# A change to a kernel

A Trainium2 kernel in raw Bass. Each change is traced through the code before it is run; then its result is given, and at the end why.

## The inputs

From the reference program:

~~~python
D_MODEL = 1024
BATCH = 1
SEQ = 256
DEPTH = 1
NSA_WIDTH = D_MODEL // 2
POOL_WIDTH = D_MODEL // 4
SGU_WIDTH = D_MODEL // 4
MIX_WIDTH = NSA_WIDTH + POOL_WIDTH + SGU_WIDTH
NSA_HEADS = 8
NSA_KV_GROUPS = 2
HEADS_PER_GROUP = NSA_HEADS // NSA_KV_GROUPS
HEAD_DIM = NSA_WIDTH // NSA_HEADS
KV_WIDTH = NSA_KV_GROUPS * HEAD_DIM
GATE_WIDTH = NSA_HEADS * 3
CMP_STRIDE = 16
CMP_LEN = 2 * CMP_STRIDE
CMP_HIDDEN = 2 * HEAD_DIM
SEL_BLOCK = 64
SEL_TOPK = 16
N_LOCAL_SEL = 2
SEL_RATIO = SEL_BLOCK // CMP_STRIDE
SEL_AGG = (1.0, 2.0, 2.0, 2.0, 1.0)
FORCE_SCORE = 1e9
WINDOW = 512
Q_BLOCK = 128
REL_BUCKETS = 32
REL_MAX_DIST = 1024
POOL_WINDOWS = (2, 4, 8, 16)
POOL_GROUPS = len(POOL_WINDOWS)
POOL_CH = POOL_WIDTH // POOL_GROUPS
SGU_GROUPS = 4
SGU_CH = SGU_WIDTH // SGU_GROUPS
SGU_CHUNK = 128
IN_WIDTHS = (NSA_WIDTH, KV_WIDTH, KV_WIDTH, KV_WIDTH, KV_WIDTH, KV_WIDTH, KV_WIDTH,
             GATE_WIDTH, POOL_WIDTH, SGU_WIDTH, SGU_WIDTH)
MEM_LEN = 256
def setup_inputs(seed=0):
    out = dict(first_inputs(seed))
    for name, value in second_inputs(seed + 1).items():
        if name != "x":
            out[name + "_2"] = value
    return out
def setup_inputs(seed=0):
    import zlib
    import numpy as np
    out = dict(_drawn_inputs(seed))
    spreads = {}
    factors = {'cmp_b1': 8.0,
     'cmp_b2': 8.0,
     'sgu_norm_b': 8.0,
     'conv_b': 6.794,
     'norm_mix_2': 5.807,
     'gdn_norm_2': 8.0,
     'dsa_q_norm_2': 8.0,
     'dsa_k_norm_2': 8.0,
     'conv_dw_b_2': 8.0,
     'conv_ln_g_2': 64.0,
     'conv_ln_b_2': 43.938,
     'norm_mem_2': 8.0,
     'norm_cross_2': 8.0,
     'xa_q_norm_2': 8.0,
     'xa_k_norm_2': 8.0,
     'norm_mlp_2': 15.185}
    for name, (base, spread) in spreads.items():
        noise = np.random.default_rng([zlib.crc32(name.encode()), seed]).standard_normal(out[name].shape)
        drawn = base * np.exp(spread * noise) if base else spread * noise
        out[name] = __import__('jax').numpy.asarray(drawn.astype(out[name].dtype))
    for name, factor in factors.items():
        out[name] = (out[name] * factor).astype(out[name].dtype)
    return out
~~~

## The kernel

This version passes the check below. Parts that the changes do not touch are left out, as marked.

~~~python
from contextlib import ExitStack
import numpy as np
import concourse.bass as bass
from concourse import mybir
F32 = mybir.dt.float32
F32R = mybir.dt.float32r
ALU = mybir.AluOpType
ACT = mybir.ActivationFunctionType
AX = mybir.AxisListType.X
P = 128
SEQ = 256
TT = SEQ // P
D = 1024
KD = D // P
# ... lines 15 to 27 left out
FFN = ((11 * D // 4) // 128) * 128
FFN_PAIRS = FFN // P
# ... lines 30 to 41 left out
MLP_UNITS = 4 * D // 256
# ... lines 43 to 52 left out
    at, out = 0, {}
# ... lines 54 to 132 left out
def plan():
    tiles = []
# ... lines 135 to 137 left out
    tiles.extend((n,) for n in ("q0", "q1", "bias_row", "kcvc", "kskw", "vsvw", "gates_parts", "pool", "gates", "u"))
    norm("memkv")
    tiles.extend((("cmp_parts",), ("cmp_h",), ("v",), ("cmp_kv",)))
    for t in range(TT):
        tiles.append(("mk", t))
        tiles.extend(("cmp_s", t, g) for g in range(GROUPS))
    tiles.extend((("pool_out",), ("sgu_out",)))
    tiles.extend(("cmp_pT", t) for t in range(TT))
    tiles.extend(("pT", t, h) for h in range(HEADS) for t in range(TT))
    tiles.append(("mk", 2))
    norm("mem")
    tiles.append(("mk", 3))
    tiles.extend(("mq", c) for c in range(3))
    norm("mem2")
    tiles.extend(("ms", t, 0) for t in range(TT))
    tiles.append(("mq", 3))
    tiles.extend(("mpT", t, 0) for t in range(TT))
    tiles.extend(("ms", t, 1) for t in range(TT))
    tiles.extend(("mo", c) for c in range(2))
    tiles.extend(("mpT", t, 1) for t in range(TT))
    tiles.extend(("mo", c) for c in range(2, 4))
# ... lines 159 to 165 stand in the diff
    tiles.extend((n,) for n in ("ug0", "ug1", "cq", "ck", "ab_parts", "dq", "dqi", "dk", "abw", "ab"))
    tiles.extend((("qkv", 0), ("qkv", 1), ("dr", 0), ("dr", 1), ("ga", 0), ("ga", 1), ("cols",)))
    tiles.extend(("qkv", i) for i in range(2, 6))
    tiles.extend((("row_sum", "all"), ("z", 0), ("br", 0), ("br", 1), ("z", 1)))
    tiles.extend((("kk", 0), ("kk", 1), ("ln_var",), ("qk", 0), ("qk", 1)))
    tiles.extend(("y", 0, t) for t in range(TT))
    for level in range(LEVELS):
        for t in range(TT):
            if level < LEVELS - 1:
                tiles.append(("y", level + 1, t))
            tiles.append(("w", level, t))
    tiles.extend((n, t) for n in ("gu", "gw") for t in range(TT))
    for n in range(NCHUNK):
        if n:
            tiles.append(("ws", n))
        if n < NCHUNK - 1:
            tiles.append(("kv", n))
        tiles.append(("go", n))
        if n == 0:
            tiles.append(("do",))
        elif n == 2:
            tiles.extend(("row_all", "xk", i) for i in range(2))
    tiles.extend((("row_sum", "o"), ("row_all", "o", 0), ("row_all", "o", 1)))
    norm("cross")
    tiles.extend((("xq", 0), ("xq_head", 2), ("xs", 0, 0), ("xs", 1, 0), ("xq", 1)))
# ... lines 191 to 197 stand in the diff
    units += [("up", 0), ("xk", 0), ("xk", 1)]
    for j in range(FFN_PAIRS + DOWN_LAG):
        if 0 < j < FFN_PAIRS:
            units.append(("up", j))
        if j >= DOWN_LAG and j % 2 == 1:
            units.append(("down", (j - DOWN_LAG) // 2))
    units += ["ug0", ("xv", 0), ("xv", 1), "ug1", "cq", "ck", "ab"] + [("qkv", i) for i in range(6)] + [("z", 0), ("z", 1)]
    units += [("out2", i) for i in MIX_ORDER]
    units += [("xq", 0), ("xq", 1), ("xwo", 0), ("xwo", 1)]
    for j in range(MLP_UNITS + MLP_LAG):
        if j < MLP_UNITS:
            units.append(("m1", j))
        if j >= MLP_LAG:
            units.append(("m2", j - MLP_LAG))
# ... lines 212 to 217 left out
def block_kernel(nc, a, out):
    ctx = ExitStack()
    with ctx:
        def sb(name, shape):
            return ctx.enter_context(nc.sbuf_tensor(name, shape, F32))
        def sem(name):
            return ctx.enter_context(nc.semaphore(name))
# ... lines 225 to 250 left out
        def cut(at, *shape):
            n = int(np.prod(shape))
            assert at + n <= ARENA
            v = arena[:, at:at + n]
            if len(shape) == 1:
                return v
            names = "abcd"[:len(shape)]
            return v.rearrange(f"p ({' '.join(names)}) -> p {' '.join(names)}", **dict(zip(names, shape)))
# ... lines 259 to 269 left out
        tiles, units, fills = plan()
        TILE = {n: i for i, n in enumerate(tiles)}
        UNIT = {n: i for i, n in enumerate(units)}
        FILL = {n: i for i, n in enumerate(fills)}
        tile_full = sem("tile_full")
# ... lines 275 to 279 left out
        def bank(name):
            return banks[TILE[name] % NB]
        def full(name):
            return tile_full, TILE[name] + 1
        def drained(name):
            return tile_read[TILE[name] % NB], TILE[name] // NB + 1
        def reader(name):
            return tile_read[TILE[name] % NB]
# ... lines 288 to 300 left out
        SPLIT = {u: i for i, u in enumerate(split_units)}
        high_ready = sem("weights_high_ready")
        low_ready = sem("weights_low_ready")
# ... lines 304 to 315 left out
        low_drains.update({("mix", "wo", c): lambda c=c: drained(("mo", c)) for c in range(4)})
        low_drains.update({("mix", "xwo", c): lambda c=c: drained(("xo", c)) for c in range(2)})
# ... lines 318 to 320 left out
        last_down = SPLIT[("down", FFN_PAIRS // 2 - 1)]
        def upto(name):
            return sum(u in SPLIT for u in units[:UNIT[name] + 1]) - 1
        def ffn_ahead(j):
            return 2 if j < 4 else 3
        def before(name):
            return upto(name) - 1 if name in UNIT else -1
        def split_weights(name, *shape):
            names = "abcd"[:len(shape)]
            return slot_of(name).rearrange(
                f"p s ({' '.join(names)}) -> p s {' '.join(names)}", **dict(zip(names, shape)))
# ... lines 332 to 396 left out
        conv_norm = sem("ln_normed")
        conv_mix = sem("conv_mix_ready")
# ... lines 399 to 404 stand in the diff
        toeplitz = cut(1024, HEADS, SEQ)
        pairs = cut(3072, 2, GROUPS, SEQ)
# ... lines 407 to 422 left out
        probs = [[cut(8704 + (2048 if t else 0) + HEAD_ORDER.index(h) * (512 if t else 256), 2, P * (t + 1)) for h in range(HEADS)]
# ... lines 424 to 437 left out
        mprobs = [cut(2048 + 1024 * t, MEM_HEADS, SEQ) for t in range(TT)]
        mprobsT = cut(24576, MEM_HEADS, TT, SEQ)
# ... lines 440 to 445 stand in the diff
        act_s = {"mix": (cut_split(12800, KD, SEQ), cut_split(24576, KD, SEQ)),
                 "memkv": (xn_split[:, :].rearrange("p (k t) -> p k t", k=KD), cut_split(3072, KD, SEQ)),
                 "mix2": (cut_split(24576, KD, SEQ), cut_split(7168, KD, SEQ))}
        act_s.update({stage: (at_rest[:, 0], at_rest[:, 1]) for stage in
                      ("out", "mem", "wo", "ffn", "out2", "cross", "xwo", "mlp")})
        tail_s = cut_split(24576, 2, 2, 2, SEQ)
        def mix_part(product, p, c):
            if product in ("out", "out2") and c >= 2:
                return tail_s[:, p, c - 2]
            return act_s[product][p][:, 2 * c:2 * c + 2, :]
        slot_of_unit, held_before, in_slot = {}, {}, {}
        phases = ((SPLIT_INPUTS, (None, 20480, 8704, None, 20480, None, 20480)), (("mk", "mv"), (None, 20480)),
                  (("out", "mq", "wo", "up", "down"), (None, 20480, 12288, 8192)),
                  (SPLIT_INPUTS_2 + ("qkv", "z"), (20480, None)),
                  (("out2", "xq", "xwo", "m1", "m2"), (None, 12352, 20480, 8192)))
        for kinds, slots in phases:
            phase_units = [u for u in split_units if (u if isinstance(u, str) else u[0]) in kinds]
# ... lines 463 to 516 left out
        xqT = cut(0, XA_HEADS, SEQ)
        xq_sq = cut(1024, XA_HEADS, SEQ)
        xprobs = [cut(2048 + 1024 * t, XA_HEADS, SEQ) for t in range(TT)]
# ... lines 520 to 526 stand in the diff
        root_rows = cut(17984, 2, SEQ)
        ROOTS = {"all": (conc("root_scale"), conc("root_bias"), root_rows[:, 0, :]),
                 "o": (1.0 / P, eps_col(EPS), root_rows[:, 1, :])}
# ... lines 530 to 532 left out
            return stats[:, c:c + 1]
        hT_free = {"mix": None, "memkv": full(("gates_parts",)), "mem": acc_filled(("mv", 3)), "mem2": acc_filled(("out", 3)), "ffn": full(("mk", 3)),
                   "mix2": None, "cross": full(("ab_parts",)), "mlp": full(("xq", 1))}
# ... lines 536 to 549 stand in the diff
            if u in LAST_OF_UNIT:
                continue
            product = u[0]
            if last_unit[product] == u:
                LAST_OF_UNIT[u] = acc_filled((product, 3))
            else:
                spent += 1
                SPENT[u] = spent
                LAST_OF_UNIT[u] = (unit_spent, spent)
# ... lines 559 to 602 left out
        def _(sp):
            def load(u):
                i = UNIT[u]
                if i >= RING:
                    held = units[i - RING]
                    sp.wait_ge(*((low_ready, SPLIT[held] + 1) if held in SPLIT else LAST_OF_UNIT[held]))
# ... lines 609 to 630 left out
        def _(pool):
            chain = [0]
            def link(ins):
                chain[0] += 1
                ins.then_inc(pool_chain, 1)
                pool.wait_ge(pool_chain, chain[0])
# ... lines 637 to 679 left out
            for t in range(TT):
# ... lines 681 to 683 left out
                pool.tensor_tensor(v_n[:, t, :], v_n[:, t, :], parc("sgu_b"), ALU.add).then_inc(sgu_normed, 1)
# ... lines 685 to 747 left out
        def _(act):
            chain = [0]
            def link(ins):
                chain[0] += 1
                ins.then_inc(act_chain, 1)
                act.wait_ge(act_chain, chain[0])
            def square(name, views):
# ... lines 755 to 759 left out
                elif name[0] in ("ffn", "mix2"):
                    spare = xn[:, name[1], :]
                for j, v in enumerate(views):
                    ins = act.activation(spare[:, 0:v.shape[-1]], v, ACT.Square, accum_out=stat(name, j))
                    if j < len(views) - 1:
                        link(ins)
                ins.then_inc(squares, 1)
            def drain(name, dst, src, func=ACT.Copy, **kw):
                act.wait_ge(*full(name))
                return act.activation(dst, src, func, **kw)
            split_done = [0]
            def high_parts(last):
                while split_done[0] < min(last + 1, len(split_units)):
                    i = split_done[0]
                    u = split_units[i]
                    act.wait_ge(*loaded(u))
                    if held_before[u] is not None:
                        act.wait_ge(*LAST_OF_UNIT[held_before[u]])
                    act.activation(slot_of(u)[:, 0, :], weights(u, 2048), ACT.Copy).then_inc(high_ready, 1)
                    split_done[0] += 1
            def high_rows(stage):
                for t in range(TT):
                    for half in range(2):
                        act.wait_ge(*drained(("normT", stage, t, half)))
                        act.activation(act_s[stage][0][:, 4 * half:4 * half + 4, P * t:P * t + P],
                                       norm_target.get(stage, hT)[:, 4 * half:4 * half + 4, P * t:P * t + P], ACT.Copy
# ... lines 786 to 792 left out
            def halves(name):
                return bank(name)[:, :].rearrange("p (c t) -> p c t", c=2)
            for i in range(2):
                name = (f"q{i}",)
                drain(name, qT[:, 2 * i:2 * i + 2, :], halves(name), scale=DK ** -0.5).then_inc(reader(name), 1)
                high_parts(upto("kskw") + i)
            drain(("kcvc",), kcvcT, halves(("kcvc",))).then_inc(reader(("kcvc",)), 1)
# ... lines 800 to 807 left out
            drain(("kskw",), keysT, halves(("kskw",))).then_inc(reader(("kskw",)), 1)
            high_parts(upto("u"))
            drain(("vsvw",), values.rearrange("p j t d -> p t j d"),
                  bank(("vsvw",))[:, :].rearrange("p (t j d) -> p t j d", t=TT, j=2)).then_inc(reader(("vsvw",)), 1)
            drain(("gates_parts",), gate_parts, bank(("gates_parts",))[:, 0:SEQ]).then_inc(reader(("gates_parts",)), 1)
            high_parts(upto("v"))
            drain(("gates",), gates.rearrange("p t h b -> p t (h b)"),
# ... lines 815 to 818 left out
            drain(("pool",), pool_a[:, :, 16:272], halves(("pool",))).then_inc(reader(("pool",)), 1)
            drain(("u",), uT, halves(("u",)), ACT.Gelu_apprx_tanh).then_inc(reader(("u",)), 1)
            high_parts(upto(("mk", 0)))
            drain(("cmp_parts",), cmp_parts, bank(("cmp_parts",))[:, 0:2 * P].rearrange("p (v d) -> p v d", v=2)
# ... lines 823 to 830 left out
            drain(("v",), v_g, halves(("v",)), ACT.Gelu_apprx_tanh).then_inc(reader(("v",)), 1)
# ... lines 832 to 841 left out
            for t in range(TT):
                head_exps(t, 0, HEADS // 2)
                high_parts(upto(("mv", 0)) + t)
                drain(("mk", t), kmT[:, 2 * t:2 * t + 2, :], halves(("mk", t))).then_inc(reader(("mk", t)), 1)
# ... lines 846 to 849 left out
            for t in range(TT):
                for half in range(2):
                    f = ("mv", 2 * t + half)
                    act.wait_ge(*acc_filled(f))
                    act.activation(vm[:, t, 512 * half:512 * half + 512], acc(f)[:, :], ACT.Copy).then_inc(acc_read, 1)
            def high_mix(product, c, src, ready=None):
                if ready is not None:
                    act.wait_ge(*ready)
                act.activation(mix_part(product, 0, c), src, ACT.Copy).then_inc(acts_high, 1)
# ... lines 859 to 877 left out
            def drain_keys(c):
                drain(("mk", c), kmT[:, 2 * c:2 * c + 2, :], halves(("mk", c))).then_inc(reader(("mk", c)), 1)
# ... lines 880 to 885 left out
            def drain_queries(c):
                drain(("mq", c), qmT[:, 2 * c:2 * c + 2, :], halves(("mq", c)), scale=MEM_DIM ** -0.5).then_inc(reader(("mq", c)), 1)
            for c in range(3):
# ... lines 889 to 896 left out
                elif c == 1:
                    high_parts(upto(("wo", 0)))
                    for t in range(TT):
                        act.wait_ge(rstd_ready, STATI[("mem2", t)] + 1)
                        act.activation(xn[:, t, :], xn[:, t, :], ACT.Copy, scale=stat(("mem2", t))).then_inc(normed, 1)
# ... lines 902 to 912 left out
            for c in range(4):
                high_mix("wo", c, halves(("mo", c)), full(("mo", c)))
            high_parts(upto(("up", 1)))
            post_squares("wo", "wo_post")
            next_squares("ffn", 2)
            def drain_cross_keys(c):
                drain(("xk", c), xkT[:, 2 * c:2 * c + 2, :], halves(("xk", c))).then_inc(reader(("xk", c)), 1)
            drain_cross_keys(0)
            high_rows("ffn")
            drain_cross_keys(1)
# ... lines 923 to 948 stand in the diff
            def drain_cross_values(t):
                drain(("cross_v", t), xv[:, t, :], bank(("cross_v", t))[:, :]).then_inc(reader(("cross_v", t)), 1)
# ... lines 951 to 955 left out
            drain(("ug1",), gate_s, halves(("ug1",)), ACT.Sigmoid).then_inc(reader(("ug1",)), 1)
            high_parts(upto("ck"))
            drain(("cq",), cqT, halves(("cq",))).then_inc(reader(("cq",)), 1)
            high_parts(upto(("qkv", 0)))
            drain(("ck",), ckvT, bank(("ck",))[:, 0:SEQ])
            act.activation(kidxT, bank(("ck",))[:, SEQ:512], ACT.Copy).then_inc(reader(("ck",)), 1)
            high_parts(upto(("qkv", 1)))
            drain(("ab_parts",), ab_parts, bank(("ab_parts",))[:, 0:SEQ]).then_inc(reader(("ab_parts",)), 1)
            drain(("dq",), dqT, halves(("dq",))).then_inc(reader(("dq",)), 1)
            drain(("dqi",), dqiT, halves(("dqi",))).then_inc(reader(("dqi",)), 1)
            drain(("dk",), dkT, bank(("dk",))[:, 0:SEQ])
            act.activation(dv, bank(("dk",))[:, SEQ:SEQ + P].rearrange("p (t d) -> p t d", t=TT), ACT.Copy
                           ).then_inc(reader(("dk",)), 1)
            name = ("abw",)
            drain(name, w_idx, bank(name)[:, 0:8].rearrange("p (t n) -> p t n", t=TT), ACT.Copy, scale=1.0 / 16
                  ).then_inc(reader(name), 1)
            act.wait_ge(rows_cleared, 1)
            drain(("ab",), row_tmp[0:4, 0, :], bank(("ab",))[0:4, 0:SEQ], ACT.Identity, bias=parc("dt_bias")[0:4, :])
# ... lines 974 to 1008 left out
            def row_root(tag):
                scale, bias, roots = ROOTS[tag]
                name = ("row_sum", tag)
                drain(name, roots, bank(name)[:, 0:SEQ], ACT.Sqrt, scale=scale, bias=bias).then_inc(reader(name), 1)
            for i in range(1, 6):
# ... lines 1014 to 1020 left out
                if i == 1:
                    for n in range(2):
                        drain(("dr", n), exp_decay[:, 2 * n:2 * n + 2, :], halves(("dr", n)), ACT.Exp
                              ).then_inc(reader(("dr", n)), 1)
                    for t in range(TT):
                        drain(("ga", t), gamma[t], bank(("ga", t))[:, 0:SEQ].rearrange("p (h i) -> p h i", h=GDN_HEADS),
# ... lines 1027 to 1034 left out
            drain(("z", 0), zT[:, 0:2, :], halves(("z", 0)), ACT.Silu).then_inc(reader(("z", 0)), 1)
            act.wait_ge(*acc_drained(("ln_mean", 0)))
            act.activation(conv_sq, conv_y, ACT.Square).then_inc(conv_sq_ready, 1)
            drain(("z", 1), zT[:, 2:4, :], halves(("z", 1)), ACT.Silu).then_inc(reader(("z", 1)), 1)
            high_parts(upto(("out2", MIX_ORDER[0])))
            name = ("ln_var",)
            drain(name, conv_sq[:, 0, :], bank(name)[:, 0:SEQ], ACT.Sqrt, scale=1.0 / SEQ, bias=eps_col(EPS)
                  ).then_inc(reader(name), 1)
            def inverse_steps(level):
                for t in range(TT):
# ... lines 1045 to 1047 left out
                    drain(name, pair_of[t], bank(name)[:, :].rearrange("p (h w i) -> p h w i", h=GDN_HEADS, w=2)
# ... lines 1049 to 1076 left out
            for t in range(TT):
                drain(("gu", t), u_n[t], bank(("gu", t))[:, :].rearrange("p (h d) -> p h d", h=GDN_HEADS)
                      ).then_inc(reader(("gu", t)), 1)
            for t in range(TT):
                drain(("gw", t), wT[t], bank(("gw", t))[:, :].rearrange("p (h d) -> p h d", h=GDN_HEADS)
# ... lines 1082 to 1087 left out
            for n in range(NCHUNK):
                name = ("go", n)
                drain(name, oT[:, :, CHUNK * n:CHUNK * n + CHUNK],
                      bank(name)[:, 0:4 * CHUNK].rearrange("p (h i) -> p h i", h=GDN_HEADS)).then_inc(reader(name), 1)
                if n == 0:
                    drain(("do",), mixT[:, 4:6, :], halves(("do",))).then_inc(reader(("do",)), 1)
# ... lines 1094 to 1115 left out
            def cross_queries(h, n, name, at):
                src = bank(name)[:, at:at + SEQ * n].rearrange("p (c t) -> p c t", c=n)
                drain(name, xq_sq[:, h:h + n, :], src, ACT.Square).then_inc(xq_squares, 1)
                act.activation(xqT[:, h:h + n, :], src, ACT.Copy, scale=parc("xq_norm")).then_inc(reader(name), 1)
            def cross_exps(hp):
                for t in range(TT):
                    if hp == 1 and t == 1:
                        high_mix("xwo", 0, halves(("xo", 0)), full(("xo", 0)))
# ... lines 1124 to 1135 left out
            high_parts(upto(("m1", 0)))
            high_mix("xwo", 1, halves(("xo", 1)), full(("xo", 1)))
            high_parts(upto(("m1", 1)))
            squares_of_sum("xwo", "mlp")
            high_rows("mlp")
# ... lines 1141 to 1153 stand in the diff
        def _(dve):
            chain = [0]
            def link(ins):
                chain[0] += 1
                ins.then_inc(dve_chain, 1)
                dve.wait_ge(dve_chain, chain[0])
# ... lines 1160 to 1163 left out
            def low_rows(stage, t, half):
                high, low = act_s[stage]
                at = slice(4 * half, 4 * half + 4), slice(P * t, P * t + P)
                dve.wait_ge(*high_there(("rows", stage, t, half)))
                dve.tensor_tensor(low[:, *at], norm_target.get(stage, hT)[:, *at], high[:, *at], ALU.subtract
                                  ).then_inc(acts_low, 1)
            def norm_by_token_tile(stage):
# ... lines 1171 to 1180 left out
                        dve.tensor_tensor(to[:, 4 * half:4 * half + 4, P * t:P * t + P],
                                          bank(name)[:, :].rearrange("p (k t) -> p k t", k=4), g,
                                          ALU.mult).then_inc(reader(name), 1)
# ... lines 1184 to 1189 stand in the diff
                    dve.wait_ge(*free)
                pieces = [(t, half) for t in range(TT) for half in range(2)]
                for t, half in pieces:
# ... lines 1193 to 1202 left out
            def low_parts(last):
                while split_done[0] < min(last + 1, len(split_units)):
                    i = split_done[0]
                    dve.wait_ge(high_ready, i + 1)
                    slot = slot_of(split_units[i])
                    dve.tensor_tensor(slot[:, 1, :], weights(split_units[i], 2048), slot[:, 0, :], ALU.subtract
                                      ).then_inc(low_ready, 1)
                    split_done[0] += 1
# ... lines 1211 to 1251 left out
            def compressed_scores(t):
                for g in range(GROUPS):
# ... lines 1254 to 1256 left out
                    dve.tensor_tensor(cmp_p[:, t, hs, 0:NCMP],
                                      bank(name)[:, 0:HG * NCMP].rearrange("p (h c) -> p h c", h=HG),
                                      cmp_bias[:, t, hs, :], ALU.add).then_inc(reader(name), 1)
# ... lines 1260 to 1263 left out
                dve.tensor_tensor(cmp_p[:, t, :, 0:NCMP], cmp_p[:, t, :, 0:NCMP],
                                  soft[:, t, 0, :, 0:1].broadcast_to([P, HEADS, NCMP]), ALU.add).then_inc(neg_max, 1)
# ... lines 1266 to 1349 left out
            def post_norm(product, stage, n_gain):
                dve.wait_ge(gain_in, 16 * n_gain)
                for t in range(TT):
# ... lines 1353 to 1359 left out
                    dve.tensor_tensor(x[:, t, :], x[:, t, :], xn[:, t, :], ALU.add).then_inc(x_done, 1)
# ... lines 1361 to 1403 left out
                memory_lows(c)
            low_parts(upto(("up", 1)))
# ... lines 1406 to 1422 stand in the diff
                    dve.wait_ge(unit_spent, SPENT[("down", (j - 4) // 2)])
                dve.tensor_tensor(prod_s[j % 4][:, 0, :], act_g[j % 2], conv[j % 3][:, 1, :], ALU.mult)
                link(dve.tensor_tensor(prod[j % 2], act_g[j % 2], conv[j % 3][:, 1, :], ALU.mult))
                dve.tensor_tensor(prod_s[j % 4][:, 1, :], prod[j % 2], prod_s[j % 4][:, 0, :], ALU.subtract
                                  ).then_inc(gated, 1)
# ... lines 1428 to 1437 stand in the diff
            low_parts(upto("ug1"))
            link(dve.memset(y_pad[:, :, 0:CONV_TAPS - 1], 0.0))
# ... lines 1440 to 1447 left out
            def conv_taps(first, end):
                y = conv_y[:, 0, :]
                for w in range(first, min(end, CONV_TAPS)):
                    src = y_pad[:, 0, w:w + SEQ]
                    if w == 0:
                        ins = dve.tensor_scalar(y, src, dw[:, 0, 0:1], parc("dw_b")[:, 0:1], ALU.mult, ALU.add)
                    else:
                        ins = dve.scalar_tensor_tensor(out=y, in0=src, scalar=dw[:, 0, w:w + 1], in1=y, op0=ALU.mult,
                                                       op1=ALU.add)
# ... lines 1457 to 1663 left out
            for n in range(NCHUNK):
# ... lines 1665 to 1669 left out
                else:
# ... lines 1671 to 1673 left out
                    dve.scalar_tensor_tensor(out=v_new[r, :, :], in0=heads(name)[r, :, :], scalar=-1.0, in1=u_n[t][r, :, :],
                                             op0=ALU.mult, op1=ALU.add).then_inc(reader(name), 1)
# ... lines 1676 to 1709 left out
            def add_product(product):
                for t in range(TT):
                    for half in range(2):
# ... lines 1713 to 1715 left out
                        dve.tensor_tensor(x[:, t, c], acc(f)[:, :], x[:, t, c], ALU.add).then_inc(acc_read, 1)
# ... lines 1717 to 1720 left out
            def cross_means(hp):
                dve.wait_ge(*acc_filled(("xq_sums", hp)))
                dve.tensor_scalar(xq_root[:, hp], acc(("xq_sums", hp))[:, 0:4].rearrange("p (t j) -> p t j", t=TT),
                                  P * EPS, None, ALU.add).then_inc(acc_read, 1)
            def cross_maxima(hp):
                for t in range(TT):
                    name = ("xs", t, hp)
                    dve.wait_ge(*full(name))
                    high = xsoft[:, hp, 0, t]
# ... lines 1730 to 1732 left out
                    dve.tensor_tensor(high, high, xq_root[:, hp, t], ALU.mult).then_inc(x_max, 1)
# ... lines 1734 to 1759 left out
            low_parts(upto(("m1", 0)))
            cross_lows(1)
            low_parts(upto(("m1", 1)))
            add_product("xwo")
            scale_rows("mlp", lambda t: x[:, t, :])
            drain_norm("mlp")
# ... lines 1766 to 1773 stand in the diff
            low_parts(len(split_units) - 1)
            add_product("m2")
        @block.tensor
        def _(pe):
            def open_tile(name):
                i = TILE[name]
                if i >= NB:
                    pe.wait_ge(tile_read[i % NB], i // NB)
                return banks[i % NB]
# ... lines 1783 to 1805 left out
            def column_parts(name, unit):
                ps = open_tile(name)
                pe.wait_ge(*loaded(unit))
# ... lines 1809 to 1815 left out
            def pair_by_token_tile(name, unit, stage):
                ps = open_tile(name)
                pe.wait_ge(*loaded(unit))
# ... lines 1819 to 1855 left out
            def split_pair(name, stage, unit=None, between=None):
                ps = open_tile(name)
                unit = name if unit is None else unit
                pe.wait_ge(low_ready, SPLIT[unit] + 1)
                w = split_weights(unit, KD, 256)
                for c in range(2):
                    for k in range(KD):
                        if between is not None:
                            between(KD * c + k)
# ... lines 1865 to 1870 stand in the diff
                for k in range(KD):
                    ins = split_matmul(ps[:, 0:SEQ], lambda p: w[:, p, k, P * c:P * c + P],
                                       lambda p: act_s[stage][p][:, k, :], k == 0, k == KD - 1)
                ins.then_inc(tile_full, 1)
            def split_steps(unit, first, last, lhs, steps):
                w = split_weights(unit, 2, D)
                for kk, t, half in steps:
                    ins = split_matmul(acc((unit[0], 2 * t + half))[:, :], lambda p: lhs(p, kk, t),
# ... lines 1879 to 1882 left out
            def split_tall(name, unit, stage, between=None):
                ps = open_tile(name)
                pe.wait_ge(low_ready, SPLIT[unit] + 1)
                w = split_weights(unit, KD, 256)
# ... lines 1887 to 1893 left out
            def split_product_unit(unit, first, last, lhs):
                pe.wait_ge(low_ready, SPLIT[unit] + 1)
# ... lines 1896 to 1906 left out
            def split_last_units(unit_names, first, lhs, ready=None):
                for t in range(TT):
                    for n, unit in enumerate(unit_names):
                        if t == 0:
                            if ready is not None:
                                pe.wait_ge(*ready(n))
                            pe.wait_ge(low_ready, SPLIT[unit] + 1)
# ... lines 1914 to 2104 left out
            for t in range(TT):
                pe.wait_ge(acc_read, FILL[("out", 2 * t + 1)] - 3)
                for n, c in enumerate(early):
                    if t == 0:
                        pe.wait_ge(*low_there(("mix", "out", c)))
                        pe.wait_ge(low_ready, SPLIT[("out", c)] + 1)
# ... lines 2111 to 2180 left out
            split_last_units([("wo", c) for c in (2, 3)], False,
                             lambda n, p, kk, t: act_s["wo"][p][:, 2 * (2 + n) + kk, P * t:P * t + P],
# ... lines 2183 to 2185 left out
            norm_T_and_keys("ffn", 8, ("xk", 1), mixT)
            open_product("down")
            for j in range(FFN_PAIRS + DOWN_LAG):
# ... lines 2189 to 2195 stand in the diff
                    if i == FFN_PAIRS // 2 - 1:
                        split_last_units([("down", i)], False,
                                         lambda n, p, kk, t: prod_s[(2 * i + kk) % 4][:, p, P * t:P * t + P])
# ... lines 2199 to 2208 left out
            split_pair(("ug0",), "mix2", "ug0")
            split_pair(("ug1",), "mix2", "ug1")
            split_pair(("cq",), "mix2", "cq")
            split_pair(("ck",), "mix2", "ck")
# ... lines 2213 to 2390 left out
            def out2_part(steps):
                for n, kk, t, half in out2_steps[:steps]:
                    c = MIX_ORDER[n]
                    if (kk, t, half) == (0, 0, 0):
# ... lines 2395 to 2397 left out
                        pe.wait_ge(low_ready, SPLIT[("out2", c)] + 1)
# ... lines 2399 to 2540 left out
            pe.wait_ge(low_ready, SPLIT[("xq", 1)] + 1)
# ... lines 2542 to 2559 left out
            def xwo_steps(c, steps):
                return split_steps(("xwo", c), c == 0, c == 1,
                                   lambda p, kk, t: act_s["xwo"][p][:, 2 * c + kk, P * t:P * t + P], steps)
# ... lines 2563 to 2566 left out
            pe.wait_ge(low_ready, SPLIT[("xwo", 0)] + 1)
# ... lines 2568 to 2573 left out
            pe.wait_ge(low_ready, SPLIT[("xwo", 1)] + 1)
            for t in range(TT):
                xwo_steps(1, rows_of(t))
            norm_T("mlp", 14)
            open_product("m2")
            for j in range(MLP_UNITS):
                if j == 0:
# ... lines 2581 to 2587 stand in the diff
                    split_product_unit(("m2", i), i == 0, False,
                                       lambda p, kk, t: relu2_s[i % 3][:, p, kk, P * t:P * t + P])
            last_two = (MLP_UNITS - 2, MLP_UNITS - 1)
            split_last_units([("m2", i) for i in last_two], False,
                             lambda n, p, kk, t: relu2_s[last_two[n] % 3][:, p, kk, P * t:P * t + P],
                             lambda n: (relu_sq, last_two[n] + 1))
def pack(n, spec, parts):
    c = np.zeros((P, n), np.float32)
    for name, v in parts.items():
# ... lines 2597 to 2608 left out
    both = {}
# ... lines 2610 to 2672 left out
~~~

## The check

Each version is built for the chip and then run in the instruction-level simulator with its race detector on. The run must end, and the outputs must be finite and agree with the reference within bounds. A version can fail by a data race, a semaphore race, a deadlock, NaN or inf, wrong values, a read of memory that it has not written, or a refusal by the build. The simulator fills memory that was never written with NaN and refuses most reads of bytes that still belong to an earlier tile. The race detector takes semaphore waits and drains, with what follows from them, as order. Queue order serves between TensorE's matmuls and transposes, except in the row-tile case below; on another engine it does not order a compute instruction's write after an earlier compute instruction's read, whatever the distance. It also counts as data races, when nothing orders them, two engines on one PSUM bank and 32-partition quadrant, reads included; two matmuls from different row tiles of one tiling mode into one bank and quadrant; and two Pool instructions in which different Q7 cores both read or both write the same 16 partitions, the cores being counted from each operand's start partition. A wait on an engine's compute instruction covers its earlier compute instructions. Most reads of SBUF or PSUM bytes last written under another tensor's name are refused, padding included.

## Change 1, to the kernel above

~~~diff
--- before.py
+++ after.py
@@ -159,7 +159,7 @@
     tiles.append(("xk", 0))
     norm("ffn")
     tiles.append(("xk", 1))
-    tiles.extend(("up", j) for j in range(FFN_PAIRS))
+    tiles.extend(("up", j, c) for j in range(FFN_PAIRS) for c in range(2))
     tiles.append(("cross_v", 0))
     norm("mix2")
     tiles.append(("cross_v", 1))
@@ -191,7 +191,8 @@
     tiles.extend((("xpT", 0, 0), ("xpT", 1, 0), ("xs", 0, 1), ("xs", 1, 1)))
     tiles.extend((("xo", 0), ("xpT", 0, 1), ("xpT", 1, 1), ("xo", 1)))
     norm("mlp")
-    tiles.extend(("m1", j) for j in range(MLP_UNITS))
+    tiles.append(("m1", 0))
+    tiles.extend(("m1", j, c) for j in range(1, MLP_UNITS) for c in range(2))
     units = ["q0", "q1", "kcvc", "kskw", "vsvw", "gates", "pool", "u", "v", "cmp_w1k", "cmp_w1v"]
     units += [("mk", 0), ("mk", 1)] + [("mv", c) for c in range(4)] + [("out", c) for c in MIX_ORDER]
     units += [("mq", 0), ("mk", 2), ("mk", 3)] + [("mq", c) for c in range(1, 4)] + [("wo", c) for c in range(4)]
@@ -399,6 +400,8 @@
         x_max = sem("cross_neg_max")
         x_weighed = sem("cross_probs_weighed")
         relu_sq = sem("mlp_squared")
+        relu_full = sem("mlp_square_full")
+        conv_tapped = sem("ffn_conv_tapped")
         relu_high = sem("mlp_square_high")
         mix_tail = sem("mix_tail_ready")
         qT = cut(0, 4, SEQ)
@@ -440,6 +443,7 @@
         msoft = small[:, 0:TT * 3 * MEM_HEADS].rearrange("p (t k h) -> p t k h", t=TT, k=3)
         conv = [cut(512 * i, 2, SEQ) for i in range(3)]
         act_g = [cut(1536 + 256 * i, SEQ) for i in range(2)]
+        up_sum = [cut(2560 + 512 * i, 2, SEQ) for i in range(2)]
         prod = [cut(2048 + 256 * i, SEQ) for i in range(2)]
         prod_s = [cut_split(16384 + 512 * i, 2, SEQ) for i in range(4)]
         at_rest = cut_split(4096, 2, KD, SEQ)
@@ -520,7 +524,7 @@
         xprobsT = cut(16448, XA_HEADS, TT, SEQ)
         xsoft = cut(18496, 2, 2, TT, 2)
         xq_root = cut(18512, 2, TT, 2)
-        relu_h = [cut(512 * i, 2, SEQ) for i in range(2)]
+        m1_sum = [cut(512 * i, 2, SEQ) for i in range(2)]
         relu2 = [cut(1024 + 512 * i, 2, SEQ) for i in range(2)]
         relu2_s = [cut_split(16448 + 1024 * i, 2, 2, SEQ) for i in range(3)]
         xk_sq = mixT[:, 0:4, :]
@@ -536,14 +540,15 @@
         LAST_OF_UNIT = {u: full((u,)) for u in ("q0", "q1", "kcvc", "kskw", "vsvw", "pool", "u", "v")}
         LAST_OF_UNIT["gates"] = full(("gates_parts",))
         LAST_OF_UNIT.update({"cmp_w1k": full(("cmp_parts",)), "cmp_w1v": full(("cmp_parts",))})
-        LAST_OF_UNIT.update({u: full(u) for u in units if u in TILE})
+        LAST_TILE = {u: u if u in TILE else (*u, 1) for u in units if u in TILE or isinstance(u, tuple) and (*u, 1) in TILE}
+        LAST_OF_UNIT.update({u: full(name) for u, name in LAST_TILE.items()})
         LAST_OF_UNIT.update({("xv", c): full(("cross_v", 1)) for c in range(2)})
         LAST_OF_UNIT.update({u: full((u,)) for u in ("cq", "ck", "ug0", "ug1")})
         LAST_OF_UNIT["ab"] = full(("ab_parts",))
         spent = 0
         last_unit = {}
         for u in units:
-            if isinstance(u, tuple) and u not in TILE:
+            if isinstance(u, tuple) and u not in LAST_TILE:
                 last_unit[u[0]] = u
         SPENT = {}
         for u in units:
@@ -923,26 +928,26 @@
             cw = parc("conv_w").rearrange("p (j g w) -> p j g w", g=2, w=3)
             cb = parc("conv_b").rearrange("p (j g) -> p j g", g=2)
             def last_tap(j):
-                name = ("up", j)
-                act.wait_ge(*full(name))
                 if j >= 3:
                     act.wait_ge(gated, j - 2)
                 for g in range(2):
-                    ins = act.activation(conv[j % 3][:, g, :], bank(name)[:, SEQ * g:SEQ * g + SEQ], ACT.Identity,
+                    act.wait_ge(*drained(("up", j, g)))
+                    ins = act.activation(conv[j % 3][:, g, :], up_sum[j % 2][:, g, :], ACT.Identity,
                                          scale=cw[:, j, g, 2:3], bias=cb[:, j, g:g + 1])
                 ins.then_inc(tap2, 1)
             def gate_gelu(j):
-                act.wait_ge(*drained(("up", j)))
+                act.wait_ge(conv_tapped, j + 1)
                 if j >= 2:
                     act.wait_ge(gated, j - 1)
                 act.activation(act_g[j % 2], conv[j % 3][:, 0, :], ACT.Gelu_apprx_tanh).then_inc(gate_act, 1)
             for j in range(FFN_PAIRS + 1):
                 if j < FFN_PAIRS:
                     high_parts(min(upto(("up", j)) + ffn_ahead(j), last_down))
+                if j >= 1:
+                    gate_gelu(j - 1)
+                if j < FFN_PAIRS:
                     last_tap(j)
                     high_parts(min(before(("up", j + 1)) + ffn_ahead(j + 1), last_down))
-                if j >= 1:
-                    gate_gelu(j - 1)
             high_parts(upto("ug0"))
             post_squares("down", "down_post")
             next_squares("mix2", 4)
@@ -1141,13 +1146,10 @@
             high_parts(upto(("m1", 2)))
             for j in range(MLP_UNITS):
                 high_parts(upto(("m1", j)) + 3)
-                if j >= 2:
-                    act.wait_ge(relu_sq, j - 1)
-                drain(("m1", j), relu_h[j % 2], halves(("m1", j)), ACT.Relu).then_inc(reader(("m1", j)), 1)
-                act.wait_ge(*drained(("m1", j)))
+                act.wait_ge(relu_full, j + 1)
                 if j >= 3:
                     act.wait_ge(unit_spent, SPENT[("m2", j - 3)])
-                act.activation(relu2_s[j % 3][:, 0], relu_h[j % 2], ACT.Square).then_inc(relu_high, 1)
+                act.activation(relu2_s[j % 3][:, 0], relu2[j % 2], ACT.Copy).then_inc(relu_high, 1)
                 high_parts(before(("m1", j + 1)) + 3)
             high_parts(len(split_units) - 1)
         @block.vector
@@ -1184,6 +1186,9 @@
                 for t in range(TT):
                     for half in range(2):
                         low_rows(stage, t, half)
+            def both_sides(name, out):
+                dve.wait_ge(*full(name))
+                return dve.tensor_tensor(out, bank(name)[:, 0:SEQ], bank(name)[:, SEQ:512], ALU.add)
             def drain_norm(stage):
                 free, to = hT_free[stage], norm_target.get(stage, hT)
                 if free is not None:
@@ -1406,17 +1411,20 @@
             post_norm("wo", "wo_post", 2)
             norm_by_token_tile("ffn")
             cw = parc("conv_w").rearrange("p (j g w) -> p j g w", g=2, w=3)
+            def sums(j):
+                for g in range(2):
+                    name = ("up", j, g)
+                    both_sides(name, up_sum[j % 2][:, g, :]).then_inc(reader(name), 1)
             def taps(j):
-                name = ("up", j)
                 dve.wait_ge(tap2, j + 1)
                 for s in (1, 2):
                     for g in range(2):
                         c = conv[j % 3][:, g, s:SEQ]
-                        ins = dve.scalar_tensor_tensor(out=c, in0=bank(name)[:, SEQ * g:SEQ * g + SEQ - s],
+                        ins = dve.scalar_tensor_tensor(out=c, in0=up_sum[j % 2][:, g, 0:SEQ - s],
                                                        scalar=cw[:, j, g, 2 - s:3 - s], in1=c, op0=ALU.mult, op1=ALU.add)
                     if s == 1:
                         link(ins)
-                ins.then_inc(reader(name), 1)
+                ins.then_inc(conv_tapped, 1)
             def gate_times_value(j):
                 dve.wait_ge(gate_act, j + 1)
                 if j >= 4:
@@ -1428,10 +1436,12 @@
             for j in range(FFN_PAIRS + 1):
                 if j < FFN_PAIRS:
                     low_parts(min(upto(("up", j)) + ffn_ahead(j), last_down))
-                    taps(j)
-                    low_parts(min(before(("up", j + 1)) + ffn_ahead(j + 1), last_down))
+                    sums(j)
                 if j >= 1:
                     gate_times_value(j - 1)
+                if j < FFN_PAIRS:
+                    low_parts(min(before(("up", j + 1)) + ffn_ahead(j + 1), last_down))
+                    taps(j)
             low_parts(upto("ug0"))
             post_norm("down", "down_post", 3)
             norm_by_token_tile("mix2")
@@ -1766,8 +1776,17 @@
             low_parts(upto(("m1", 2)))
             for j in range(MLP_UNITS):
                 low_parts(upto(("m1", j)) + 3)
-                dve.wait_ge(*drained(("m1", j)))
-                link(dve.tensor_tensor(relu2[j % 2], relu_h[j % 2], relu_h[j % 2], ALU.mult))
+                if j == 0:
+                    dve.wait_ge(*full(("m1", 0)))
+                    link(dve.tensor_copy(m1_sum[0], bank(("m1", 0))[:, :].rearrange("p (c t) -> p c t", c=2)))
+                else:
+                    for c in range(2):
+                        both_sides(("m1", j, c), m1_sum[j % 2][:, c, :]).then_inc(reader(("m1", j, c)), 1)
+                    dve.wait_ge(*drained(("m1", j, 1)))
+                    dve.wait_ge(*drained(("m1", j, 0)))
+                ins = dve.scalar_tensor_tensor(out=relu2[j % 2], in0=m1_sum[j % 2], scalar=0.0, in1=m1_sum[j % 2], op0=ALU.max,
+                                               op1=ALU.mult)
+                ins.then_inc(relu_full, 1)
                 dve.wait_ge(relu_high, j + 1)
                 dve.tensor_tensor(relu2_s[j % 3][:, 1], relu2[j % 2], relu2_s[j % 3][:, 0], ALU.subtract).then_inc(relu_sq, 1)
                 low_parts(before(("m1", j + 1)) + 3)
@@ -1865,6 +1884,20 @@
                         ins = split_matmul(ps[:, SEQ * c:SEQ * c + SEQ], lambda p: w[:, p, k, P * c:P * c + P],
                                            lambda p: act_s[stage][p][:, k, :], k == 0, k == KD - 1)
                 ins.then_inc(tile_full, 1)
+            def split_pair_sides(unit, stage):
+                pe.wait_ge(low_ready, SPLIT[unit] + 1)
+                w = split_weights(unit, KD, 256)
+                for c in range(2):
+                    ps = open_tile((*unit, c))
+                    for k in range(KD):
+                        high, low = (w[:, p, k, P * c:P * c + P] for p in range(2))
+                        if k == KD - 1:
+                            pe.matmul(ps[:, 0:SEQ], low, act_s[stage][0][:, k, :], start=False, stop=False)
+                        ins = pe.matmul(ps[:, :].rearrange("p (s t) -> p s t", s=2), high, at_rest[:, :, k, :],
+                                        start=(k == 0), stop=(k == KD - 1))
+                        if k < KD - 1:
+                            pe.matmul(ps[:, 0:SEQ], low, act_s[stage][0][:, k, :], start=False, stop=False)
+                    ins.then_inc(tile_full, 1)
             def split_chunk(name, unit, stage, c):
                 ps = open_tile(name)
                 w = split_weights(unit, KD, 256)
@@ -2189,7 +2222,7 @@
                 if j == 0:
                     rows_split("ffn")
                 if j < FFN_PAIRS:
-                    split_pair(("up", j), "ffn")
+                    split_pair_sides(("up", j), "ffn")
                 if j >= DOWN_LAG and j % 2 == 1:
                     i = (j - DOWN_LAG) // 2
                     pe.wait_ge(gated, 2 * i + 2)
@@ -2581,7 +2614,7 @@
                     pair_by_token_tile(("m1", 0), ("m1", 0), "mlp")
                     rows_split("mlp")
                 elif j < MLP_UNITS:
-                    split_pair(("m1", j), "mlp")
+                    split_pair_sides(("m1", j), "mlp")
                 if MLP_LAG <= j < MLP_UNITS:
                     i = j - MLP_LAG
                     pe.wait_ge(relu_sq, i + 1)
~~~

### Trace

1. The hunks in order.
   - Tile plan: `("up", j)` becomes `("up", j, c)`, and m1 becomes `("m1", 0)` plus `("m1", j, c)` for j from 1 to 15.
   - New semaphores `relu_full` and `conv_tapped`.
   - New buffer `up_sum`, columns 2560 to 3583. `relu_h` is renamed `m1_sum` at columns 0 to 1023.
   - `LAST_TILE` maps each split unit to its second tile.
   - ScalarE: `last_tap` reads `up_sum`, `gate_gelu` waits on `conv_tapped`, and gelu moves ahead of the tap.
   - ScalarE m1: the Relu drain is removed, and a Copy from `relu2` waits on `relu_full`.
   - VectorE: `both_sides`, `sums`, `taps` on SBUF, reordered loops, and a new m1 body.
   - TensorE: `split_pair_sides` replaces `split_pair` for up and for m1 with j >= 1.

2. `LAST_TILE`: for `("up", 3)` the tuple `("up", 3, 1)` is in TILE, so LAST_OF_UNIT becomes `full(("up", 3, 1))`, the later of its two tiles. `("m1", 0)` stays itself. A down unit has no such tile and, unless it is the last one, still gets a SPENT number. `("xv", c)` is handled as before. This closes.

3. TensorE: does the accumulation in one bank hold? For k=0, `high` with `start=True` writes all 512 columns (2 x 256 fp32 = 2 KiB, one bank). Then `low` adds to columns 0:256. For k=1..6 the order is the same. At k=7 `low` goes first and the 512-column matmul with `stop=True` is last, carrying `tile_full`. Only one start touches the bank in the group, so no bits are cleared midway. The moving operand `at_rest[:, :, k, :]` is [128, 2, 256], and both "ffn" and "mlp" rest there. Columns 0:256 hold wh·ah + wl·ah and columns 256:512 hold wh·al. This closes for the matmuls.

4. `both_sides`: `dve.tensor_tensor(out, bank(name)[:, 0:SEQ], bank(name)[:, SEQ:512], ALU.add)`. Are two PSUM inputs legal? The Trainium skill's PSUM page says a VectorE instruction may take at most one tensor input from PSUM; given two, trn2 reads the second as zeros with no error reported. On that statement the wh·al term would vanish from every up sum and from m1 sums with j >= 1. Such a value fault would be small, since al is a rounding remainder, and it could be seen only if the run reaches the comparison. Whether the build objects is not shown. This stays open as a secondary risk.

5. `up_sum` lifetime. Columns 2560 to 3583 lie above `prod` (2048 to 2559) and below `at_rest` (4096). The older names there, such as `mprobs`, belong to the memory attention or to stages before it, whose tiles precede the up tiles on TensorE. `sums(0)` waits for `full(("up", 0, 0))`. The reads of `mprobs` are before that in TensorE order. No overlap with a live ffn buffer appears in the printed cuts.

6. Could the reordered FFN loop deadlock?
   - j=0: VectorE runs sums(0), giving tile_read on both banks. ScalarE last_tap(0) waits for both drains and increments tap2 to 1. VectorE taps(0) waits tap2 >= 1 and increments conv_tapped to 1.
   - j=1: VectorE runs sums(1), then gate_times_value(0) waits gate_act >= 1. ScalarE gate_gelu(0) waits conv_tapped >= 1, which is already there. It then runs last_tap(1), and taps(1) follows.
   - j=10: gate_gelu(9) waits gated >= 8, and last_tap(10) also waits gated >= 8. Both are met, since gate_times_value(7) ran in trip 8.
   - Last trip, 22 (FFN_PAIRS = 2816/128 = 22): only gelu(21) and gate_times_value(21) run.
   
   `low_parts` before taps(j) needs the `high_parts` after last_tap(j), which itself needs sums(j) and, for j >= 3, gated >= j - 2 from an earlier trip. No cycle.

7. Races in the same loop. sums(2) overwrites `up_sum[0]`, read by ScalarE last_tap(0) and by VectorE taps(0). taps(0) waited tap2 = 1, which covers the first. gate_times_value(0) waited gate_act = 1, behind ScalarE's wait on conv_tapped = 1, which covers taps(0) as well. taps(j) reads sums written on the same engine; the path drains → ScalarE → tap2 orders that read. `conv[j % 3]` is rewritten after gated >= j-2. Closed.

8. m1, what the removed ScalarE lines carried. The old line was `drain(("m1", j), relu_h[j % 2], ...).then_inc(reader(("m1", j)), 1)`, one increment of `tile_read` per m1 tile. In the new version, for j >= 1, each `both_sides(...).then_inc(reader(("m1", j, c)), 1)` gives it. For j = 0 the line is `link(dve.tensor_copy(m1_sum[0], bank(("m1", 0))...))`, and `link` increments only `dve_chain`. Is the reader incremented elsewhere for ("m1", 0)? The following `scalar_tensor_tensor` increments `relu_full`, the subtract increments `relu_sq`, and ScalarE's Copy increments `relu_high`. None touches `tile_read`. The printed part of `pair_by_token_tile` opens the bank on TensorE; the rest is left out, but it served a tile whose single reader increment came from the ScalarE line now gone.

9. Does anyone need that increment? `open_tile` has `pe.wait_ge(tile_read[i % NB], i // NB)`. Let T = TILE[("m1", 0)], with T % NB = b and T // NB = q. After the earlier tiles in bank b, `tile_read[b]` is q. Reading ("m1", 0) should make it q+1, but it stays at q. Tile T + NB waits for q+1. PSUM has 8 banks, four of which the accumulators `acc((product, 0..3))` need, so NB is at most 4 whatever the unprinted constant is. There are 30 tiles after ("m1", 0), so T + NB always exists. With NB = 4 it is ("m1", 2, 1). No later reader on bank b can run first, because its tile is the one waiting to open.

10. Follow the stop for NB = 4. TensorE fills ("m1", 1, 0), ("m1", 1, 1) and ("m1", 2, 0), then waits in bank b for q+1. VectorE finishes j=1, sums ("m1", 2, 0), then waits on `full(("m1", 2, 1))`. ScalarE waits on `relu_full` >= 3. All three wait forever. This is certain on every schedule.

11. The rest of m1. `relu2[j % 2]` is rewritten at j=2 after VectorE waited relu_high >= 2, which lies behind relu_full = 2, and that covers the subtract of j=0. `m1_sum[0]` is covered in the same way. The `max` with 0.0 times itself gives relu squared. At j >= 1 the sums are waited through both `drained` pairs before use. Those are sound.

12. Weighing. The two-PSUM-input add would cost values or a refusal, but by the skill's statement no error is reported, and values are compared only at the end. The missing `tile_read` increment for ("m1", 0) blocks TensorE early in the MLP on every schedule, so the run is not expected to end. The forecast is a hang.

Verdict before the run: it deadlocks (chance of passing: 3 in 100).

### Result

The version was refused by the build.

~~~text
AssertionError: tensor_tensor: in0 and in1 cannot both be in PSUM; an instruction reads at most one non-scalar input from PSUM (copy one to SBUF first)
  line 1155, in block_kernel: @block.vector
  line 1439, in _: sums(j)
  line 1417, in sums: both_sides(name, up_sum[j % 2][:, g, :]).then_inc(reader(name), 1)
  line 1191, in both_sides: return dve.tensor_tensor(out, bank(name)[:, 0:SEQ], bank(name)[:, SEQ:512], ALU.add)
~~~

## Trying a fix

Step 4 named this fault: in `both_sides`, reached from `sums(j)`, in0 and in1 are both PSUM halves of one bank. One half must pass through SBUF; copying it into `out` needs no new space. Steps 8 to 10 found the absent `("m1", 0)` reader increment, also supplied.

~~~diff
--- before.py
+++ after.py
@@ -1189,5 +1189,6 @@
             def both_sides(name, out):
                 dve.wait_ge(*full(name))
-                return dve.tensor_tensor(out, bank(name)[:, 0:SEQ], bank(name)[:, SEQ:512], ALU.add)
+                link(dve.tensor_copy(out, bank(name)[:, SEQ:512]))
+                return dve.tensor_tensor(out, bank(name)[:, 0:SEQ], out, ALU.add)
             def drain_norm(stage):
                 free, to = hT_free[stage], norm_target.get(stage, hT)
@@ -1779,5 +1780,7 @@
                 if j == 0:
                     dve.wait_ge(*full(("m1", 0)))
-                    link(dve.tensor_copy(m1_sum[0], bank(("m1", 0))[:, :].rearrange("p (c t) -> p c t", c=2)))
+                    dve.tensor_copy(m1_sum[0], bank(("m1", 0))[:, :].rearrange("p (c t) -> p c t", c=2)
+                                    ).then_inc(reader(("m1", 0)), 1)
+                    dve.wait_ge(*drained(("m1", 0)))
                 else:
                     for c in range(2):
~~~

Each add now reads one PSUM half and an SBUF copy ordered by `link`; the same earlier waits protect `out` from overwriting live data. The bank is released only by the add. `("m1", 0)` gives its one `tile_read` increment, and the `drained` wait orders its copy before the square. The remaining risk is a left-out line that still names an old `("up", j)` tile or uses columns 2560 to 3583; the printed order otherwise closes. Chance of passing: 85 in 100.

The patched version passed the check.

The run confirms the patched version as a whole; it was not run on a chip. The patch cures both faults, though neither hunk was tested alone, so the hang itself stays traced and not run. It gives up the single-instruction sum: every tile of `split_pair_sides` now takes a copy, a `link` wait and an add on VectorE. The `m1` calls with `j >= 1` share the mended `both_sides`.

## Why change 1 failed

The deciding rule is that a VectorE instruction takes at most one tensor input from PSUM; the PSUM page of the Trainium skill states it, and the builder enforces it. Before the change, `split_pair` accumulated all products of one output chunk `c` in the same 256 columns, so no add of two PSUM parts was needed, and `taps` read one PSUM operand beside `conv` in SBUF. The second rule is that `open_tile` counts one `reader` increment for each tile; ScalarE's Relu drain used to give it for `("m1", 0)`.

On a chip. The build refuses this version, so no program exists and nothing reaches a chip.

The trace in hindsight. Step 4 reached the real line and the real rule, then left it open with "Whether the build objects is not shown" and treated it as a secondary risk. Step 12 then ranked the hang of steps 8 to 10 first. Two printed facts decided the order. Both operands are tensor inputs in PSUM, so the pair breaks a stated engine limit, and the check lists a refusal by the build among the ways to fail. A refusal comes before any run, so it precedes any hang. The page's "no error" describes the chip, so it was no ground for expecting the build to accept the line. Step 1 also overstates `LAST_TILE`: a unit that is itself a tile, such as `("m1", 0)` or `("mk", 0)`, maps to itself, and only the `up` units and the `m1` units with j >= 1 map to a second tile.

The second fault, from step 8, stands in the code, but the hang was not run. In the patched version the copy for `("m1", 0)` ends in a `reader` increment and is followed by a wait on `drained`. The counts in steps 6, 9 and 10 hold: 22 pairs, 30 m1 tiles after the first, and `("m1", 2, 1)` four tiles later.

To carry over. When a change gives a VectorE operation two tensor inputs, count those that lie in PSUM, whichever banks they are in; pointer scalars do not count, nor do the inputs of the `MATCH_VALUE_LOAD` + `FIND_INDEX_8` and `MATCH_VALUE_LOAD` + `MATCH_REPLACE_8` pairs. If there are two, forecast a build refusal ahead of any fault that needs the program to run.
